# A change to a kernel

A Trainium2 kernel in raw Bass. Each change is traced through the code before it is run; then its result is given, and at the end why.

## The inputs

From the reference program:

~~~python
D_MODEL = 1024
BATCH = 1
SEQ = 256
DEPTH = 1
MEM_LEN = 256
D_MIX = D_MODEL
SSD_DIM = D_MIX // 2
SSD_HEAD_DIM = 64
SSD_HEADS = SSD_DIM // SSD_HEAD_DIM
SSD_GROUPS = 2
SSD_STATE = 64
CONV_K = 4
CHUNK = 128
SB_DIM = D_MIX - SSD_DIM
SB_HEAD_DIM = 64
SB_HEADS = SB_DIM // SB_HEAD_DIM
Q_BLOCK = 128
XA_HEADS = 4
XA_HEAD_DIM = 128
XA_DIM = XA_HEADS * XA_HEAD_DIM
D_FF = 4 * D_MODEL
EPS = 1e-5
GN = SSD_GROUPS * SSD_STATE
CONV_DIM = SSD_DIM + 2 * GN
IN_DIM = SSD_DIM + CONV_DIM + SSD_HEADS + 3 * SB_DIM
DEPTH_2 = 2
N_MIXERS = 2
N_CONV_LAYERS = (DEPTH_2 + N_MIXERS - 1) // N_MIXERS
N_NSA_LAYERS = DEPTH_2 // N_MIXERS
CONV_WIDTH = 31
N_HEADS = 16
HEAD_DIM = 64
N_KV = 4
GROUP = N_HEADS // N_KV
ROT_DIM = HEAD_DIM // 4
ROPE_THETA = 500000.0
CMP_LEN = 32
CMP_STRIDE = 16
CMP_HIDDEN = 256
SEL_LEN = 64
SEL_TOPK = 16
WINDOW = 512
D_FF_2 = 2816
FFN_CONV_WIDTH = 3
EPS_2 = 1e-6
PROJ_SIZES = (N_HEADS * HEAD_DIM,) + (N_KV * HEAD_DIM,) * 6 + (3 * N_HEADS,)
def setup_inputs(seed=0):
    out = dict(first_inputs(seed))
    for name, value in second_inputs(seed + 1).items():
        if name != "x":
            out[name + "_2"] = value
    return out
def setup_inputs(seed=0):
    import zlib
    import numpy as np
    out = dict(_drawn_inputs(seed))
    spreads = {}
    factors = {'conv_b': 3.416,
     'ssd_norm_g': 4.237,
     'sb_norm_g': 4.076,
     'norm_xa_g': 8.0,
     'norm_mem_g': 8.0,
     'norm_ff_g': 3.09,
     'conv_b_pw1_2': 3.88,
     'conv_ln_b_2': 4.075,
     'nsa_q_norm_2': 8.0,
     'nsa_kc_norm_2': 8.0,
     'nsa_ks_norm_2': 8.0,
     'nsa_kw_norm_2': 8.0,
     'nsa_pe_k_2': 8.0,
     'ffn_b_dw_2': 4.377}
    for name, (base, spread) in spreads.items():
        noise = np.random.default_rng([zlib.crc32(name.encode()), seed]).standard_normal(out[name].shape)
        drawn = base * np.exp(spread * noise) if base else spread * noise
        out[name] = __import__('jax').numpy.asarray(drawn.astype(out[name].dtype))
    for name, factor in factors.items():
        out[name] = (out[name] * factor).astype(out[name].dtype)
    return out
~~~

## The kernel

This version passes the check below. Parts that the changes do not touch are left out, as marked.

~~~python
from contextlib import ExitStack
import numpy as np
import concourse.bass as bass
from concourse import mybir
P = 128
T = 256
TT = T // P
D = 1024
KD = D // P
CH = 1024
RAW = 6
SPL = 4
# ... lines 13 to 22 left out
N_CMP = (T - 32) // 16 + 1
# ... lines 24 to 34 left out
START = {}
_n = 0
for _name, _count in LAYERS:
    START[_name] = _n
# ... lines 39 to 83 left out
def program(nc, x_d, mem_d, stream_d, vec_d, const_d, small_d, out_d):
    stack = ExitStack()
    with stack:
        def sb(name, shape, dt=F32, where=stack):
            return where.enter_context(nc.sbuf_tensor(name, shape, dt))
        sems = {}
        def sem(name):
            if name not in sems:
                sems[name] = stack.enter_context(nc.semaphore(name))
            return sems[name]
# ... lines 94 to 98 left out
        XH, XL = sb("XH", [P, KD, T], F32R), sb("XL", [P, KD, T], F32R)
# ... lines 100 to 111 left out
        EPS = sb("EPS", [P, 2])
        RST = sb("RST", [P, TT])
# ... lines 114 to 118 left out
        A = group([("XP", [P, 6, T + 4], F32), ("CV", [P, 6, T], F32), ("XB", [P, 6, T], F32),
                   ("ZT", [P, 4, T], F32), ("QT", [P, 4, T], F32), ("KT", [P, 4, T], F32),
                   ("V", [P, TT, 512], F32), ("MEM", [P, KD, T], F32),
                   ("MK", [P, 4, T], F32), ("MV", [P, TT, 512], F32),
                   ("DTR", [P, TT, 8], F32), ("DT", [P, TT, 8], F32), ("DTE", [P, TT, 8], F32), ("AN", [P, TT, 8], F32),
                   ("EAL", [P, 8], F32), ("ABC", [P, TT, 8, P], F32), ("MM0", [P, 8, P], F32),
# ... lines 125 to 149 left out
        GU, UH, UL, TA, APD, CA, SA, VA = (C[n] for n in ("GU", "UH", "UL", "TA", "AP_", "CA", "SA", "VA"))
        E = group([("HS", [P, 6, 2, T], F32),
                   ("QN", [P, 8, T], F32), ("QP", [P, 8, T], F32), ("KN", [P, 2, T], F32), ("KR", [P, 4, T], F32),
                   ("KCV", [P, 4, T], F32), ("CBUF", [P, 2, 4, T], F32),
# ... lines 154 to 160 stand in the diff
        acc = stack.enter_context(nc.psum_tensor("acc", [P, 2, 512], F32))
        big = stack.enter_context(nc.psum_tensor("big", [P, 4, 512], F32))
        mis = stack.enter_context(nc.psum_tensor("mis", [P, 2, 512], F32))
        raw_loaded = [sem(f"raw_loaded{i}") for i in range(RAW)]
        w_high, w_low, w_used = sem("w_high"), sem("w_low"), sem("w_used")
        acc_free = sem("acc_free")
# ... lines 167 to 169 left out
        dve_chain, act_chain, pool_chain = sem("dve_chain"), sem("act_chain"), sem("pool_chain")
        def vec(name, i=0):
            return VEC[:, VCOL[name] + i:VCOL[name] + i + 1]
        def gain(name, k):
            return vec(GAIN[name], 8 * int(name[-1]) + k if name[-2] == "_" else k)
        def x_count(name, k):
            return 8 * (PREP[name] - 1) + k + 1
        def con(name, a=0, b=None):
            w = dict(CONSTS)[name]
            return CON[:, CCOL[name] + a:CCOL[name] + (w if b is None else b)]
# ... lines 180 to 182 left out
        TILE = {}
        n = 0
        for name, count in [("xbc", 6), ("q", 4), ("k", 4), ("z", 4), ("v", 2), ("mem_k", 4), ("mem_v", 2),
                            ("w_out", 8), ("xq", 4), ("ff", FF_TILES), ("pw1", 16), ("pw2", 8),
                            ("ffn0", 2 * UP_TILES), ("nsa_kc", 2), ("nsa_vc", 2), ("nsa_ks", 2), ("nsa_kw", 2),
                            ("nsa_q", 2), ("ck_w1", 1), ("cv_w1", 1), ("nsa_q2", 6), ("nsa_v", 2), ("nsa_out", 8), ("ffn1", 2 * UP_TILES)]:
# ... lines 189 to 194 left out
        class Chain:
            def __init__(self, eng, sem_):
                self.eng, self.sem, self.base, self.k, self.turn, self.per = eng, sem_, 0, 0, None, 0
            def add(self, ins):
# ... lines 199 to 204 left out
            def link(self, ins):
                self.eng.wait_ge(self.sem, self.add(ins))
# ... lines 207 to 228 left out
        XSTAT = DSX[:, :].rearrange("p (s a t) -> p s a t", s=3, a=2)
# ... lines 230 to 247 left out
        def XO(h):
            return (mis[:, 1, 0:T], mis[:, 1, 0:T], acc[:, 0, 0:T], acc[:, 1, 0:T])[h]
        def XS(h):
            return acc[:, h % 2, :]
# ... lines 252 to 258 stand in the diff
        PCT = H1T
        SC, PC = (GY[:, i:i + 2, :].rearrange("p k (a n) -> p (k a) n", n=16) for i in (0, 2))
        HREP = GY[:, 4:6, :].rearrange("p s (h m) -> p s h m", h=2)
        HE = GY[:, 6:8, :]
        QR, RH, SH, LH, T1, T2 = (HS[:, i] for i in range(6))
# ... lines 264 to 268 left out
        NORMED = 12
        STEPS = 16
        def normed_chunk(n):
            return START["nsa_ks"] + n if n < 6 else START["nsa_q2"] + n - 6
        def normed_tile(n):
            return TILE["nsa_ks"] + n if n < 6 else TILE["nsa_q2"] + n - 6
        def pe_nsa(pe, tile, token_part, three, rstd_columns, chunk_ready, acc_ready):
            def head_sums(n):
# ... lines 277 to 285 stand in the diff
                    pe.wait_ge(sem("hrot_read"), n)
                x = KN[:, n % 2] if n < 4 else QN[:, n - 4]
                pe.matmul(mis[:, 1, 0:T], con("rope"), x, start=True, stop=True,
                          skip_group_check=True).then_inc(sem("rope_ps"), 1)
            for i in range(4):
                tile(START["nsa_kc"] + i, TILE["nsa_kc"] + i, XH, XL, base=(xl_ready, 8 * PREP["mix2_1"]) if i == 0 else None,
# ... lines 292 to 294 left out
            for tt in range(TT):
                for k in range(KD):
                    ins = pe.matmul(big[:, 3, 64 * tt:64 * tt + 48], G[:, k, tt * P:tt * P + P],
# ... lines 298 to 300 left out
            def compress():
                for kv in range(2):
# ... lines 303 to 305 left out
                    for i in range(4):
                        c = START["ck_w1"] + 4 * kv + i
                        chunk_ready(c)
                        for b in range(4):
                            kb = 4 * i + b
                            o = acc[0:60, t % 2, 0:T]
# ... lines 312 to 315 left out
                        ins.then_inc(w_used, 1)
            def turn_hidden():
                pe.wait_ge(sem("h1t_done"), 2)
                for i in range(4):
                    ins = pe.transpose(big[:, 0, P * i:P * i + 60], H1T[0:60, i // 2, P * (i % 2):P * (i % 2) + P],
                                       con("ident")[0:60, 0:60])
                ins.then_inc(sem("h1_ps"), 1)
            def compress_out():
                pe.wait_ge(sem("hrep_done"), 1)
                for ht in range(2):
                    ins = pe.matmul(big[:, 2, 0:60], small("ck_w2")[:, P * ht:P * ht + P], H1[:, ht, :], start=ht == 0,
                                    stop=ht == 1, skip_group_check=True)
                ins.then_inc(sem("kc_ps"), 1)
                for s_ in range(2):
                    for ht in range(2):
                        ins = pe.matmul(big[:, 1, P * s_:P * s_ + P], HREP[:, s_, ht, :],
# ... lines 332 to 334 left out
            def cmp_scores():
                pe.wait_ge(sem("kb_done"), 4)
                pe.wait_ge(sem("vb_done"), 1)
                pe.wait_ge(sem("hqn_done"), NORMED)
                for tt in range(TT):
                    for j in range(8):
                        ins = pe.matmul(big[:, tt, 32 * j:32 * j + P], QN[:, j, tt * P:tt * P + P], KB[:, j // 4, :],
                                        start=True, stop=True, skip_group_check=True)
                ins.then_inc(sem("sc_ps"), 1)
            for n in range(NORMED + 2):
                if n < NORMED:
# ... lines 346 to 371 stand in the diff
                    for e in range(2):
                        h = slice(64 * e, 64 * e + 64)
                        pe.matmul(big[:, 2 * br + e, o:o + n], QP[h, j, q], k[h, 0:n], start=o == 0, stop=True,
                                  skip_group_check=True)
# ... lines 376 to 379 left out
            def turn(i):
# ... lines 381 to 383 left out
                for e in range(2):
                    for b in range(3):
                        c = (b + 1) % 3
                        ins = pe.transpose(mis[:, e, c * P:c * P + P], PP(i)[:, e, b * P:b * P + P], con("ident"))
                ins.then_inc(sem("at_t"), 1)
            def outputs(i):
                j, br = i // 2, i % 2
                o = acc[:, j % 2, 0:T]
                if br == 0:
                    q = slice(32 * (j % 4), 32 * (j % 4) + 32)
# ... lines 394 to 397 left out
                    pe.matmul(o, VB[q, j // 4, :], PCT[q, j // 4, :], start=True, stop=False, skip_group_check=True)
                pe.wait_ge(sem("at_pt"), i + 1)
                for m in range(2):
                    for e in range(2):
                        v = 128 * (2 * (j // 4) + e) + 64 * br
                        ins = pe.matmul(o[64 * e:64 * e + 64, m * P:T], NV[:, m, v:v + 64],
# ... lines 404 to 406 left out
            def turn_compressed():
                pe.wait_ge(acc_free, TILE["nsa_out"])
                pe.wait_ge(sem("pc_done"), 1)
                for s_ in range(2):
                    for tt in range(TT):
                        ins = pe.transpose(acc[:, 1, s_ * T + tt * P:s_ * T + tt * P + P],
                                           PC.rearrange("p (t j) n -> p t (j n)", t=2)[:, tt, s_ * P:s_ * P + P],
                                           con("ident"))
                ins.then_inc(sem("pct_ps"), 1)
# ... lines 416 to 421 stand in the diff
                    turn_compressed()
                if i >= 4:
                    outputs(i - 4)
        def act_nsa(act, ch, sp, rstd):
            link = ch.link
            def square(n, ready):
                act.wait_ge(acc_free, ready)
# ... lines 429 to 439 stand in the diff
            for kv in range(2):
                for i in range(2):
                    sp.to(START["nsa_kc"] + 2 * kv + i + 1 + AHEAD)
                act.wait_ge(acc_free, TILE["nsa_kc"] + 2 * kv + 2)
# ... lines 444 to 448 left out
            def sigmoid(x):
                link(act.activation(x, x, ACT.Ln, bias=1.0))
                return act.activation(x, x, ACT.Exp, scale=-1.0)
            def z_high(kv):
                act.wait_ge(sem("zf_done"), kv + 1)
                act.activation(ZH[:, kv], ZF[:, kv], ACT.Copy).then_inc(sem("zh_done"), 1)
            for n in range(NORMED + 1):
                if n < NORMED:
                    sp.to(normed_chunk(n) + 1 + AHEAD)
# ... lines 458 to 463 stand in the diff
                    z_high(1)
                if n == 3:
                    act.wait_ge(sem("rsn_done"), 1)
                    act.wait_ge(sem("gate_ps"), 1)
                    for tt in range(TT):
                        last = ch.add(act.activation(GT[:, tt], big[:, 3, 64 * tt:64 * tt + 48], ACT.Exp,
                                                     scale=RSN[:, tt:tt + 1]))
                    act.wait_ge(act_chain, last)
                    sigmoid(GT[:, :, :]).then_inc(sem("gates"), 1)
                if n == 5:
                    sp.to(START["nsa_q2"] + AHEAD)
                    for kv in range(2):
# ... lines 476 to 484 stand in the diff
            sp.to(START["nsa_out"] + AHEAD)
            for i in range(STEPS + 5):
                if i < STEPS:
# ... lines 488 to 490 left out
                    for e in range(2):
                        for tt, (a, b) in ((1, (0, T)), (0, (T, P + T))):
                            ins = act.activation(PP(i)[:, e, a:b], big[:, 2 * (i % 2) + e, a:b], ACT.Exp,
                                                 bias=RM3[:, i % 3, e, 2 - 2 * tt:3 - 2 * tt],
                                                 accum_out=RM[:, i % 3, 0, 2 * e + tt:2 * e + tt + 1])
# ... lines 496 to 501 stand in the diff
                if i >= 6 and i % 2 == 0:
                    j = (i - 6) // 2
                    act.wait_ge(sem("at_o"), 2 * j + 2)
                    act.activation(YH[:, j], acc[:, j % 2, 0:T], ACT.Copy).then_inc(yh_ready, 1)
        def dve_nsa(dve, ch, sp, used, scaled, rstd_done):
            link = ch.link
            link(dve.tensor_scalar(GQ8[:, 0:1], vec("q_g"), 0.125, None, ALU.mult))
            link(dve.tensor_copy(IDR[:, :], con("ident")))
            dve.tensor_copy(NCR[:, :, :], con("neg_causal").unsqueeze(1).broadcast_to([P, 2, P])).then_inc(
                sem("consts_rounded"), 1)
            rstd_done("mix2_1")
            for i in range(4):
                used(START["nsa_kc"] + i)
                scaled(KCV[:, i], TILE["nsa_kc"] + i, wait=False)
                sp.to(START["nsa_kc"] + i + 1 + AHEAD)
            def normed(n):
                dve.wait_ge(sem("hrs_done"), n + 1)
                x = KN[:, n % 2] if n < 4 else QN[:, n - 4]
                g = vec("ks_g") if n < 2 else vec("kw_g") if n < 4 else GQ8[:, 0:1]
                dve.scalar_tensor_tensor(x, QR[:, n % 2], g, RH[:, n % 2], ALU.mult, ALU.mult).then_inc(sem("hqn_done"), 1)
            def rotated(n):
                x = KN[:, n % 2] if n < 4 else QN[:, n - 4]
                if n >= 6:
                    dve.wait_ge(sem("hp_done"), n - 5)
                dve.wait_ge(sem("hqn_done"), n + 1)
                link(dve.tensor_tensor(T1[:, n % 2], x, con("cos"), ALU.mult))
                dve.wait_ge(sem("rope_ps"), n + 1)
                dve.tensor_tensor(T2[:, n % 2], mis[:, 1, 0:T], con("sin"), ALU.mult).then_inc(sem("hrot_read"), 1)
                if n < 4:
                    dve.wait_ge(sem("hrot_read"), n + 1)
                    dve.tensor_tensor(KR[:, n], T1[:, n % 2], T2[:, n % 2], ALU.add).then_inc(sem("kr_done"), 1)
            def positions(kv):
                dve.wait_ge(sem(f"cbuf_loaded{kv}"), 64)
                pe_ = "pe_k" if kv == 0 else "pe_v"
                for a in range(2):
                    x = CBUF[:, kv, :, 16 * a:16 * a + 240].rearrange("p g (n b two) -> p b g n two", b=8, two=2)[:, :, :, :, 0]
                    v = VEC[:, VCOL[pe_] + 8 * a:VCOL[pe_] + 8 * a + 8].unsqueeze(2).unsqueeze(2).broadcast_to([P, 8, 4, N_CMP])
                    last = ch.add(dve.tensor_tensor(ZF[:, kv, 8 * a:8 * a + 8, :].rearrange("p b (g n) -> p b g n", g=4),
                                                    x, v, ALU.add))
                dve.wait_ge(dve_chain, last)
                dve.sem_inc(sem("zf_done"), 1)
            def gate_inputs():
                dve.wait_ge(sem("rst_ps"), 2)
                link(dve.tensor_copy(RST[:, :], big[:, 2, 0:2]))
                dve.tensor_scalar(RSN[:, :], RST[:, :], -1.0, None, ALU.mult).then_inc(sem("rsn_done"), 1)
            def hidden_tiles():
                for kv in range(2):
                    c, t = START["ck_w1"] + 4 * kv, TILE["ck_w1"] + kv
                    sp.to(c + 4 + AHEAD)
                    used(c + 3)
                    dve.tensor_copy(H1T[0:60, kv], acc[0:60, t % 2, 0:T]).then_inc(acc_free, 1)
            def hidden_turned():
# ... lines 554 to 556 left out
                ch.add(dve.tensor_copy(H1[:, :, :], h1[:, 0, :, 0:60]))
                for s_ in range(2):
                    for ht in range(2):
                        o = HREP[:, s_, ht, :].rearrange("p (i e n) -> p i e n", i=4, e=2)[:, :, :, 0:N_CMP]
                        x = h1[:, 1, ht, 30 * s_:30 * s_ + 30].rearrange("p (e n) -> p e n", e=2).unsqueeze(1).broadcast_to(
                            [P, 4, 2, N_CMP])
                        last = ch.add(dve.tensor_copy(o, x))
                dve.wait_ge(dve_chain, last)
                dve.sem_inc(sem("hrep_done"), 1)
            def compressed():
                dve.wait_ge(sem("kc_ps"), 1)
                dve.tensor_copy(KC[:, :], big[:, 2, 0:60]).then_inc(sem("kc_copied"), 1)
# ... lines 569 to 574 stand in the diff
                    used(normed_chunk(n))
                    if n >= 2:
                        dve.wait_ge(sem("hqn_done"), n - 1)
                        dve.wait_ge(sem("hsq_done"), n - 1)
                    scaled(QR[:, n % 2], normed_tile(n), wait=False)
                    sp.to(normed_chunk(n) + 1 + AHEAD)
                if n >= 2:
# ... lines 582 to 587 stand in the diff
                    gate_inputs()
                if 2 <= n <= 3:
                    kv = n - 2
                    dve.wait_ge(sem("zh_done"), kv + 1)
                    dve.tensor_tensor(ZL[:, kv], ZF[:, kv], ZH[:, kv].bitcast(F32),
# ... lines 593 to 595 left out
                if 6 <= n <= 7:
                    kv = n - 6
                    he = HE[0:60, kv]
                    dve.wait_ge(sem("h1_sigmoid"), kv + 1)
                    dve.tensor_tensor(H1T[0:60, kv], H1T[0:60, kv], he, ALU.mult).then_inc(sem("h1t_done"), 1)
                if n == 8:
# ... lines 602 to 630 stand in the diff
                gate = GT.rearrange("p t (h x) -> p (t h) x", x=3)[:, :, 0]
                link(dve.tensor_tensor(CM[:, 3, :], CM[:, 2, :], gate, ALU.mult))
# ... lines 633 to 647 stand in the diff
                    for c, (a, b) in ((0, (0, T)), (2, (T, P + T))):
                        dve.tensor_reduce(m[:, :, c], big[:, 2 * (i % 2):2 * (i % 2) + 2, a:b], AX, ALU.max,
# ... lines 650 to 656 stand in the diff
                    if i >= 5:
                        dve.wait_ge(sem("at_o"), i - 4)
                    dve.tensor_copy(PT[:, (i - 3) % 2], mis[:, :, 0:384]).then_inc(sem("at_pt"), 1)
                if i >= 6 and i % 2 == 0:
                    j = (i - 6) // 2
                    dve.wait_ge(yh_ready, Y_BASE["nsa"] + j + 1)
                    dve.tensor_tensor(YL[:, j], acc[:, j % 2, 0:T], YH[:, j].bitcast(F32), ALU.subtract).then_inc(yl_ready, 1)
        def pool_nsa(pool):
            for x in (KB[:, :, :], HREP[:, :, :, :], PC[:, :, :]):
                pool.memset(x, 0.0).then_inc(sem("nsa_zeros"), 1)
            for n in range(4, NORMED):
                pool.wait_ge(sem("hrot_read"), n + 1)
                pool.tensor_tensor(QP[:, n - 4], T1[:, n % 2], T2[:, n % 2], ALU.add).then_inc(sem("hp_done"), 1)
            for i in range(STEPS):
                j, br, g = i // 2, i % 2, RG[:, i % 3]
                inverse = RM[:, i % 3, 1, :].rearrange("p (e t) -> p e t", e=2)
                gate = GT.rearrange("p t (h x) -> p h t x", x=3)[:, 2 * j:2 * j + 2, :, 1 + br]
                pool.wait_ge(sem("at_inverse"), i + 1)
                if i == 0:
                    pool.wait_ge(sem("gates"), 1)
                for c, n, tt in ((0, 2, 1), (2, 1, 0)):
                    pool.tensor_tensor(g[:, :, c:c + n], inverse[:, :, tt:tt + 1].broadcast_to([P, 2, n]),
                                       gate[:, :, tt:tt + 1].broadcast_to([P, 2, n]), ALU.mult).then_inc(sem("at_rg"), 1)
# ... lines 680 to 713 left out
        def _(pe):
            def chunk_ready(c):
                pe.wait_ge(w_low, c + 1)
            def acc_ready(t):
                pe.wait_ge(acc_free, t - 1)
# ... lines 719 to 723 left out
            def even_products(c, n, bank=1):
                chunk_ready(c)
                for _ in range(n):
                    pe.matmul(mis[:, bank, 0:T], WH[:, c % SPL, 0:P], WH[:, c % SPL, 0:T], start=True, stop=True,
                              skip_group_check=True)
            def sum_square(name, k):
                n = SQ_COUNT.get(name, 8)
                pe.wait_ge(sq_ready, SQ_BASE[name] + k + 1)
                ins = pe.matmul(mis[:, 0, 0:T], ONES[:, :], SQ[:, k], start=k == 0, stop=k == n - 1,
# ... lines 733 to 748 left out
            def tile(c, t, hi, lo, base=None, slot=None, bank=None, first=False, norm=None, out=None):
# ... lines 750 to 754 left out
                for k in range(KD):
# ... lines 756 to 759 left out
                    if k == KD - 1:
                        ins.then_inc(w_used, 1)
                    if norm is not None:
                        sum_square(norm, k)
            def token_part(c0, t0, hi, lo, i, halves=range(2)):
                if i == 0 and 0 in halves:
                    acc_ready(t0)
                    acc_ready(t0 + 1)
                c = c0 + i
                if 0 in halves:
                    chunk_ready(c)
                for k in halves:
                    kk = 2 * i + k
                    wh, wl = (w[:, c % SPL, k * 512:k * 512 + 512] for w in (WH, WL))
                    for tt in range(TT):
                        o = acc[:, (t0 + tt) % 2, :]
                        xh, xl = (x[:, kk, tt * P:tt * P + P] for x in (hi, lo))
                        pe.matmul(o, xh, wh, start=kk == 0, stop=False, skip_group_check=True)
                        pe.matmul(o, xh, wl, start=False, stop=False, skip_group_check=True)
                        ins = pe.matmul(o, xl, wh, start=False, stop=kk == KD - 1, skip_group_check=True)
                if 1 in halves:
                    ins.then_inc(w_used, 1)
# ... lines 782 to 824 left out
            pe.transpose(big[:, 3, 256:384], XB[:, 4, 0:P], con("ident")).then_inc(sem("bt_ps"), 1)
# ... lines 826 to 905 left out
            def out_part(js, ks):
# ... lines 907 to 910 left out
                for k in ks:
                    pe.wait_ge(yl_ready, Y_BASE["mixer"] + k + 1)
                    for j in js:
                        ins = three(out_bank(j), (START["w_out"] + j) % SPL, k * P, YH[:, k], YL[:, k], k == 0, k == KD - 1)
                        if k == KD - 1:
                            ins.then_inc(w_used, 1)
# ... lines 917 to 947 left out
            def xa_scores(h):
                pe.wait_ge(acc_free, TILE["xq"] + h + 1)
# ... lines 950 to 972 left out
            def wide(c, slot, uh, ul, first, last):
# ... lines 974 to 979 left out
                ins.then_inc(w_used, 1)
# ... lines 981 to 1089 left out
        def _(act):
            ch = Chain(act, act_chain)
            link = ch.link
            def high(turn, per, cs):
                act.wait_ge(raw_loaded[cs % RAW], plus(turn, 16 * per // RAW, 16 * (cs // RAW + 1)))
                if cs >= SPL:
                    act.wait_ge(w_used, plus(turn, per, cs - SPL + 1))
                act.activation(WH[:, cs % SPL], WR[:, cs % RAW], ACT.Copy).then_inc(w_high, 1)
            sp = Splitter(high)
            def prep_one(name, k):
# ... lines 1100 to 1103 left out
                act.activation(XH[:, k], X[:, k], ACT.Copy, scale=gain(name, k)).then_inc(xh_ready, 1)
                act.activation(SQ[:, k], X[:, k], ACT.Square).then_inc(sq_ready, 1)
# ... lines 1106 to 1108 left out
            def rstd(name, out):
# ... lines 1110 to 1112 left out
                act.activation(out[:, :], LNV[:, :], ACT.Exp, scale=-0.5).then_inc(rstd_ready, 1)
            def y_high(stage, k):
                act.wait_ge(gy_ready, GY_BASE[stage] + k + 1)
                act.activation(YH[:, k], GY[:, k], ACT.Copy).then_inc(yh_ready, 1)
# ... lines 1117 to 1126 left out
            for k in range(KD):
                act.activation(SQ[:, k], MEM[:, k], ACT.Square).then_inc(sq_ready, 1)
# ... lines 1129 to 1138 left out
            act.wait_ge(acc_free, TILE["z"] + 4)
# ... lines 1140 to 1144 left out
            act.activation(DTE[:, :, :], DTE[:, :, :], ACT.Ln, bias=1.0).then_inc(sem("dte_done"), 1)
            sp.to(START["mem_k"] + 2 + AHEAD)
            act.wait_ge(sem("ds_in"), 1)
            act.activation(DS[:, :], DS[:, :], ACT.Exp).then_inc(sem("ds_done"), 1)
            act.wait_ge(sem("seg_ps"), 2)
            act.activation(EA[:, :, :], big[:, 2:4, :].rearrange("p a (h l) -> p (a h) l", h=4),
                           ACT.Exp).then_inc(sem("ea_done"), 1)
            def sb_soft(h):
# ... lines 1153 to 1158 left out
                act.activation(e, e, ACT.Ln, bias=1.0).then_inc(sem("sb_ln"), 1)
            def sb_exp(h):
                act.wait_ge(sem("sb_arg"), h + 1)
                w = SBW[:, h % 4, :]
                act.activation(w, w, ACT.Exp).then_inc(sem("sb_we"), 1)
            for c in range(TT):
                act.wait_ge(sem("seg_done"), 8 * c + 8)
                act.activation(SEG[c], SEG[c], ACT.Exp).then_inc(sem("seg_exp"), 1)
# ... lines 1167 to 1174 left out
            for p in range(4):
                act.wait_ge(sem("ys_done"), p + 1)
                act.activation(SQ[:, p], YS(p), ACT.Square).then_inc(sq_ready, 1)
# ... lines 1178 to 1195 left out
            for p in range(4):
                act.wait_ge(sem("os_done"), p + 1)
                act.activation(SQ[:, p], OS[:, p], ACT.Square).then_inc(sq_ready, 1)
# ... lines 1199 to 1206 left out
            def xa_exp(h):
                act.wait_ge(sem("xa_nm"), h + 1)
                for tt in range(TT):
                    ch.add(act.activation(SEG_P(h)[:, tt, :], XS(h)[:, tt * T:tt * T + T], ACT.Exp,
                                          bias=XSTAT[:, 0, h % 2, tt:tt + 1], accum_out=XSTAT[:, 1, h % 2, tt:tt + 1]))
                act.wait_ge(act_chain, ch.value())
                act.sem_inc(sem("xa_p"), 1)
            def xa_turned(h):
                act.wait_ge(sem("xa_t"), h + 1)
                act.activation(XPT(h).rearrange("p m t -> p (m t)"), mis[:, 0, :], ACT.Copy).then_inc(sem("xa_pt"), 1)
            def xa_high(h):
                act.wait_ge(sem("xa_o"), h + 1)
                act.activation(YH[:, h], XO(h), ACT.Copy).then_inc(yh_ready, 1)
# ... lines 1220 to 1231 left out
            def u_split(turn, per, us):
                act.wait_ge(gu_ready, plus(turn, per, us + 1))
                act.activation(UH[:, us % 2], GU[:, us % 2], ACT.Copy).then_inc(u_high, 1)
# ... lines 1235 to 1252 left out
            for k in range(KD):
                if k % 2 == 0:
                    act.wait_ge(sem("x_res"), k // 2 + 1)
                act.activation(SQ[:, k], X[:, k], ACT.Square).then_inc(sq_ready, 1)
# ... lines 1257 to 1269 left out
            for j in range(8):
                sp.to(C0 + 2 * j + 1 + AHEAD)
                act.wait_ge(acc_free, TILE["pw1"] + 2 * j + 1)
                act.activation(SG[:, j % 2], SG[:, j % 2], ACT.Sigmoid,
                               bias=vec("b_pw1", 2 * j)).then_inc(sem("gate_done"), 1)
# ... lines 1275 to 1277 left out
            for k in range(KD):
                act.wait_ge(sem("cx_centred"), k + 1)
                act.activation(SQ[:, k], CX[:, k], ACT.Square).then_inc(sq_ready, 1)
            rstd("ln", RS2)
            for k in range(KD):
                act.wait_ge(gy_ready, GY_BASE["pw2"] + k + 1)
                silu = ch.add(act.activation(GY[:, k], GY[:, k], ACT.Silu, bias=vec("ln_b", k), scale=vec("ln_g", k)))
                if k >= 1:
                    act.wait_ge(act_chain, silu - 1)
                    act.activation(YH[:, k - 1], GY[:, k - 1], ACT.Copy).then_inc(yh_ready, 1)
            act.wait_ge(act_chain, silu)
            act.activation(YH[:, KD - 1], GY[:, KD - 1], ACT.Copy).then_inc(yh_ready, 1)
# ... lines 1290 to 1328 left out
        def _(dve):
# ... lines 1330 to 1342 left out
            def used(c, turn=0, per=0):
                dve.wait_ge(w_used, plus(turn, per, c + 1))
            def scaled(out, ts, turn=0, per=0, wait=True):
                dve.tensor_tensor(out, acc[:, ts % 2, 0:T], RS[:, :], ALU.mult).then_inc(acc_free, 1)
                if wait:
                    dve.wait_ge(acc_free, plus(turn, per, ts + 1))
# ... lines 1349 to 1359 left out
            def residual(ts, k, name):
                dve.tensor_tensor(X[:, k], acc[:, ts % 2, 0:T], X[:, k], ALU.add).then_inc(x_ready, 1)
# ... lines 1362 to 1390 left out
            for j in range(4):
                used(START["q"] + j)
                t = TILE["q"] + j
                dve.scalar_tensor_tensor(QT[:, j], acc[:, t % 2, 0:T], 0.125, RS[:, :], ALU.mult,
                                         ALU.mult).then_inc(acc_free, 1)
# ... lines 1396 to 1398 left out
            for j in range(4):
                sp.to(START["k"] + j + 1 + AHEAD)
                used(START["k"] + j)
                dve.tensor_tensor(KT[:, j], acc[:, (TILE["k"] + j) % 2, 0:T], RS[:, :], ALU.mult).then_inc(acc_free, 1)
# ... lines 1403 to 1414 left out
            for tt in range(TT):
                dve.tensor_scalar(V[:, tt], acc[:, (TILE["v"] + tt) % 2, :], RST[:, tt:tt + 1], None,
                                  ALU.mult).then_inc(acc_free, 1)
# ... lines 1418 to 1433 left out
            def mem_key(j, ahead=True):
# ... lines 1435 to 1437 left out
                dve.tensor_copy(MK[:, j], acc[:, (TILE["mem_k"] + j) % 2, 0:T]).then_inc(acc_free, 1)
# ... lines 1439 to 1491 left out
            dve.tensor_copy(ST[:, :], mis[:, 0, 0:256]).then_inc(sem("ce_done"), 1)
# ... lines 1493 to 1501 left out
            for p in range(4):
                dve.scalar_tensor_tensor(XP[:, p, 0:T], XB[:, p], vec("d_skip", p),
                                         big[:, 2 + p // 2, (p % 2) * T:(p % 2) * T + T], ALU.mult,
                                         ALU.add).then_inc(sem("y_read"), 1)
# ... lines 1506 to 1511 left out
            def out_tile(p):
                dve.wait_ge(sem("sb_o"), p + 1)
                dve.tensor_copy(OS[:, p], mis[:, 1, 0:T]).then_inc(sem("os_done"), 1)
# ... lines 1515 to 1549 left out
            for tt in range(TT):
                dve.tensor_copy(MV[:, tt], acc[:, (TILE["mem_v"] + tt) % 2, :]).then_inc(acc_free, 1)
# ... lines 1552 to 1575 left out
            for j in range(2, KD):
                used(START["w_out"] + j)
                if j in (2, 3):
                    dve.tensor_tensor(X[:, j], big[:, j - 2, 0:T], X[:, j], ALU.add).then_inc(x_ready, 1)
# ... lines 1580 to 1583 left out
            def add_wide(c, layer, ready, count=1, norm=None):
# ... lines 1585 to 1587 left out
                for b in range(4):
# ... lines 1589 to 1593 left out
                    dve.tensor_tensor(x, big[:, b, :], x, ALU.add).then_inc(ready, count)
# ... lines 1595 to 1610 left out
            for i in range(XA_HEADS):
# ... lines 1612 to 1616 left out
                dve.scalar_tensor_tensor(QT[:, i], big[:, i, 0:T], float(P) ** -0.5, RS[:, :], ALU.mult,
                                         ALU.mult).then_inc(acc_free, 1)
# ... lines 1619 to 1680 left out
            def gated(j):
                dve.wait_ge(acc_free, TILE["pw1"] + 2 * j + 2)
# ... lines 1683 to 1685 left out
                dve.scalar_tensor_tensor(UPAD[:, j % UPS, CONV_W - 1:CONV_W - 1 + T], AT[:, j % 2], vec("b_pw1", 2 * j + 1), SG[:, j % 2],
                                         ALU.add, ALU.mult).then_inc(sem("up_ready"), 1)
# ... lines 1688 to 1696 left out
            def conv_out(j):
                dve.wait_ge(sem("taps_ps"), j + 1)
                dve.tensor_tensor(CX[:, j], big[:, j % 4, 0:T], CD[:, j % 2], ALU.add).then_inc(sem("cx_whole"), 1)
# ... lines 1700 to 1720 left out
            for j in range(KD):
                used(START["pw2"] + j)
                t = TILE["pw2"] + j
                dve.scalar_tensor_tensor(X[:, j], acc[:, t % 2, 0:T], vec("b_pw2", j), X[:, j], ALU.add,
                                         ALU.add).then_inc(x_ready, 1)
                after_residual(j, "ffn2_0")
                sp.to(START["pw2"] + j + 1 + AHEAD)
            def ffn(i):
                C0, T0 = START[f"ffn{i}"], TILE[f"ffn{i}"]
                base_u, base_s = FF_TILES + i * UP_TILES, i * UP_TILES
                def step(turn, js, ca):
# ... lines 1732 to 1744 left out
                    dve.scalar_tensor_tensor(CA[:, s], APD[:, s, 2:2 + T], w(2), CA[:, s], ALU.mult,
                                             ALU.add).then_inc(sem("fconv_done"), 1)
# ... lines 1747 to 1785 left out
        def _(pool):
# ... lines 1787 to 1803 left out
            pool.memset(EPS[:, 0:1], EPS1).then_inc(sem("ones_done"), 1)
            pool.memset(EPS[:, 1:2], EPS2).then_inc(sem("ones_done"), 1)
# ... lines 1806 to 1862 left out
def kernel(**inputs):
# ... lines 1864 to 1924 left out
    def by_tile(w):
# ... lines 1926 to 1928 left out
    smalls = np.concatenate([by_tile(dt), by_tile(gate_cols), by_tile(np.tile(a["nsa_ck_w2_2"][0], (1, 2))),
                             by_tile(np.tile(a["nsa_cv_w2_2"][0], (1, 2)))], axis=1)
# ... lines 1931 to 1942 left out
~~~

## The check

Each version is built for the chip and then run in the instruction-level simulator with its race detector on. The run must end, and the outputs must be finite and agree with the reference within bounds. A version can fail by a data race, a semaphore race, a deadlock, NaN or inf, wrong values, a read of memory that it has not written, or a refusal by the build. The simulator fills memory that was never written with NaN and refuses most reads of bytes that still belong to an earlier tile.

## Change 1, to the kernel above

~~~diff
--- before.py
+++ after.py
@@ -154,7 +154,7 @@
                    ("NV", [P, TT, 512], F32), ("GT", [P, TT, 48], F32), ("RSN", [P, TT], F32),
                    ("ZF", [P, 2, 16, 60], F32),
                    ("H1T", [P, 2, T], F32), ("H1", [P, 2, 60], F32), ("KB", [P, 2, P], F32),
-                   ("KC", [P, 60], F32), ("VB", [P, 2, P], F32), ("GQ8", [P, 2], F32),
+                   ("KC", [P, 60], F32), ("KS", [P, 2, 60], F32), ("VB", [P, 2, P], F32), ("GQ8", [P, 2], F32),
                    ("CM", [P, 4, 32], F32),
                    ("RM", [P, 3, 2, 4], F32), ("RM3", [P, 3, 2, 3], F32), ("RG", [P, 3, 2, 3], F32),
                    ("IDR", [P, P], F32R), ("NCR", [P, 2, P], F32R)])
@@ -252,7 +252,7 @@
         def XPT(h):
             return CV[:, 2 * (h % 2):2 * (h % 2) + 2, :]
         HS, QN, QP, KN, KR, KCV, CBUF, NV, GT = (E[n] for n in ("HS", "QN", "QP", "KN", "KR", "KCV", "CBUF", "NV", "GT"))
-        ZF, H1T, H1, KB, KC, VB, GQ8 = (E[n] for n in ("ZF", "H1T", "H1", "KB", "KC", "VB", "GQ8"))
+        ZF, H1T, H1, KB, KC, VB, GQ8, KS = (E[n] for n in ("ZF", "H1T", "H1", "KB", "KC", "VB", "GQ8", "KS"))
         ZH, ZL = (y.rearrange("p k t -> p (k t)")[:, 0:1920].rearrange("p (s b n) -> p s b n", s=2, b=16)
                   for y in (YH, YL))
         CM, RM, RM3, RG, RSN, IDR, NCR = (E[n] for n in ("CM", "RM", "RM3", "RG", "RSN", "IDR", "NCR"))
@@ -277,9 +277,12 @@
                 pe.wait_ge(sem("hsq_done"), n + 1)
                 if n >= 1:
                     pe.wait_ge(sem("hrs_done"), n)
-                w = T if n < NORMED else 60
-                pe.matmul(mis[:, 0, 0:w], con("block_ones"), SH[:, n % 2, 0:w], start=True, stop=True,
+                pe.matmul(mis[:, 0, 0:T], con("block_ones"), SH[:, n % 2, :], start=True, stop=True,
                           skip_group_check=True).then_inc(sem("hn_ps"), 1)
+            def compressed_sums():
+                pe.wait_ge(sem("kc_square"), 1)
+                pe.matmul(mis[:, 0, T:T + 60], con("block_ones"), KS[:, 0], start=True, stop=True,
+                          skip_group_check=True).then_inc(sem("kc_sum"), 1)
             def rotate(n):
                 pe.wait_ge(sem("hqn_done"), n + 1)
                 if n >= 1:
@@ -346,26 +349,27 @@
                     tile(normed_chunk(n), normed_tile(n), XH, XL)
                 else:
                     token_part(START["nsa_v"], TILE["nsa_v"], XH, XL, n - NORMED)
-                if n >= 1:
+                if 1 <= n <= NORMED:
                     head_sums(n - 1)
                 if n >= 2:
                     rotate(n - 2)
+                if n == 11:
+                    compressed_sums()
                 if n == 5:
                     compress()
                 if n == 8:
                     turn_hidden()
                 if n == 9:
                     compress_out()
+            cmp_scores()
             token_part(START["nsa_v"], TILE["nsa_v"], XH, XL, 2)
-            cmp_scores()
-            token_part(START["nsa_v"], TILE["nsa_v"], XH, XL, 3)
-            pe.wait_ge(sem("sc_in"), 1)
+            pe.wait_ge(sem("sc_read"), 1)
             pe.wait_ge(sem("consts_rounded"), 1)
-            pe.wait_ge(sem("hp_done"), 8)
             pe.wait_ge(sem("kr_done"), 4)
             def scores(i):
                 j, br = i // 2, i % 2
                 k = KR[:, 2 * br + j // 4, :]
+                pe.wait_ge(sem("hp_done"), j + 1)
                 if i >= 2:
                     pe.wait_ge(sem("at_exp"), i - 1)
                 for q, o, n in ((slice(P, T), 0, T), (slice(0, P), T, P)):
@@ -416,6 +420,8 @@
             for i in range(STEPS + 4):
                 if i < STEPS:
                     scores(i)
+                if i == 1:
+                    token_part(START["nsa_v"], TILE["nsa_v"], XH, XL, 3)
                 if 3 <= i <= STEPS + 2:
                     turn(i - 3)
                 if i == 3:
@@ -429,11 +435,14 @@
                 act.activation(SH[:, n % 2], QR[:, n % 2], ACT.Square).then_inc(sem("hsq_done"), 1)
             def head_rstd(n):
                 act.wait_ge(sem("hn_ps"), n + 1)
-                w = T if n < NORMED else 60
-                link(act.activation(LH[:, n % 2, 0:w], mis[:, 0, 0:w], ACT.Ln, bias=EPS[:, 1:2], scale=1.0 / 64))
+                link(act.activation(LH[:, n % 2], mis[:, 0, 0:T], ACT.Ln, bias=EPS[:, 1:2], scale=1.0 / 64))
                 if n >= 2:
                     act.wait_ge(sem("hqn_done"), n - 1)
-                act.activation(RH[:, n % 2, 0:w], LH[:, n % 2, 0:w], ACT.Exp, scale=-0.5).then_inc(sem("hrs_done"), 1)
+                act.activation(RH[:, n % 2], LH[:, n % 2], ACT.Exp, scale=-0.5).then_inc(sem("hrs_done"), 1)
+            def compressed_rstd():
+                act.wait_ge(sem("kc_sum"), 1)
+                link(act.activation(KS[:, 1], mis[:, 0, T:T + 60], ACT.Ln, bias=EPS[:, 1:2], scale=1.0 / 64))
+                act.activation(KS[:, 1], KS[:, 1], ACT.Exp, scale=-0.5).then_inc(sem("kc_rs"), 1)
             act.preload_act_table_set("natural_log_exp_and_others")
             sp.to(START["nsa_kc"] + 1 + AHEAD)
             rstd("mix2_1", RS)
@@ -458,6 +467,11 @@
                     square(n, normed_tile(n) + 1)
                 if n >= 1:
                     head_rstd(n - 1)
+                if n == 10:
+                    act.wait_ge(sem("kc_copied"), 1)
+                    act.activation(KS[:, 0], KC[:, :], ACT.Square).then_inc(sem("kc_square"), 1)
+                if n == 12:
+                    compressed_rstd()
                 if n == 1:
                     z_high(0)
                 if n == 2:
@@ -476,9 +490,6 @@
                         act.wait_ge(acc_free, TILE["ck_w1"] + kv + 1)
                         link(act.activation(HE[0:60, kv], H1T[0:60, kv], ACT.Exp, scale=-1.0))
                         sigmoid(HE[0:60, kv]).then_inc(sem("h1_sigmoid"), 1)
-            act.wait_ge(sem("kc_copied"), 1)
-            act.activation(SH[:, NORMED % 2, 0:60], KC[:, :], ACT.Square).then_inc(sem("hsq_done"), 1)
-            head_rstd(NORMED)
             sp.to(START["nsa_v"] + 2 + 4)
             act.wait_ge(sem("sc_in"), 1)
             act.activation(SC[:, :, 0:N_CMP], SC[:, :, 0:N_CMP], ACT.Exp).then_inc(sem("sc_exp"), 1)
@@ -496,6 +507,12 @@
                             if (e, tt) != (1, 0):
                                 ch.add(ins)
                     ins.then_inc(sem("at_exp"), 1)
+                if i == 1:
+                    act.wait_ge(w_used, START["nsa_v"] + 4)
+                    act.wait_ge(sem("rsn_done"), 1)
+                    for tt in range(TT):
+                        act.activation(NV[:, tt, 0:512], acc[:, (TILE["nsa_v"] + tt) % 2, :], ACT.Copy,
+                                       scale=RST[:, tt:tt + 1]).then_inc(acc_free, 1)
                 if i == 3:
                     act.wait_ge(sem("pct_ps"), 1)
                     act.activation(PCT.rearrange("p s t -> p (s t)"), acc[:, 1, :], ACT.Copy).then_inc(sem("pct_done"), 1)
@@ -569,6 +586,15 @@
                 dve.wait_ge(sem("vb_ps"), 1)
                 dve.tensor_tensor(VB[:, :, :], big[:, 1, 0:T].rearrange("p (s d) -> p s d", s=2),
                                   con("v_mask").unsqueeze(1).broadcast_to([P, 2, P]), ALU.mult).then_inc(sem("vb_done"), 1)
+            def compressed_keys():
+                dve.wait_ge(sem("kc_rs"), 1)
+                dve.wait_ge(sem("kc_copied"), 1)
+                for s_ in range(2):
+                    for e in range(2):
+                        h, g = slice(64 * e, 64 * e + 64), 2 * s_ + e
+                        dve.scalar_tensor_tensor(KB[h, s_, 16 * e:16 * e + N_CMP], KC[h, 15 * g:15 * g + 15], vec("kc_g")[h],
+                                                 KS[h, 1, 15 * g:15 * g + 15], ALU.mult,
+                                                 ALU.mult).then_inc(sem("kb_done"), 1)
             positions(0)
             for n in range(NORMED + 2):
                 if n < NORMED:
@@ -582,6 +608,8 @@
                     rotated(n - 2)
                 if 1 <= n <= NORMED:
                     normed(n - 1)
+                if n == NORMED:
+                    compressed_keys()
                 if n == 0:
                     positions(1)
                 if n == 1:
@@ -602,29 +630,27 @@
                     hidden_turned()
                 if n == 9:
                     compressed()
-            dve.wait_ge(sem("hrs_done"), NORMED + 1)
-            dve.wait_ge(sem("kc_copied"), 1)
-            for s_ in range(2):
-                for e in range(2):
-                    h, g = slice(64 * e, 64 * e + 64), 2 * s_ + e
-                    dve.scalar_tensor_tensor(KB[h, s_, 16 * e:16 * e + N_CMP], KC[h, 15 * g:15 * g + 15], vec("kc_g")[h],
-                                             RH[h, NORMED % 2, 15 * g:15 * g + 15], ALU.mult,
-                                             ALU.mult).then_inc(sem("kb_done"), 1)
             sp.to(START["nsa_v"] + 2 + 4)
             dve.wait_ge(sem("sc_ps"), 1)
             s_all = SC[:, :, 0:N_CMP]
             by_tile = s_all.rearrange("p (t h) n -> p t h n", t=2)
             mask = lambda name: con(name).rearrange("p (t n) -> p t n", t=2)[:, :, 0:N_CMP].unsqueeze(2).broadcast_to(
                 [P, 2, 16, N_CMP])
-            link(dve.tensor_tensor(by_tile, big[:, 0:2, 0:T].rearrange("p t (h n) -> p t h n", h=16)[:, :, :, 0:N_CMP],
-                                   mask("cmp_neg"), ALU.add))
+            dve.tensor_tensor(by_tile, big[:, 0:2, 0:T].rearrange("p t (h n) -> p t h n", h=16)[:, :, :, 0:N_CMP],
+                              mask("cmp_neg"), ALU.add).then_inc(sem("sc_read"), 1)
+            dve.wait_ge(sem("sc_read"), 1)
             link(dve.tensor_reduce(CM[:, 0, :], s_all, AX, ALU.max))
             link(dve.tensor_tensor(s_all, s_all, CM[:, 0, :].unsqueeze(2).broadcast_to([P, 32, N_CMP]), ALU.subtract))
             dve.sem_inc(sem("sc_in"), 1)
+            def inverse(i):
+                r = RM[:, i % 3]
+                dve.wait_ge(sem("at_exp"), i + 1)
+                dve.reciprocal(r[:, 1, :], r[:, 0, :]).then_inc(sem("at_inverse"), 1)
             def compressed_softmax():
                 dve.wait_ge(sem("sc_exp"), 1)
                 link(dve.tensor_tensor(by_tile, by_tile, mask("cmp_01"), ALU.mult))
                 link(dve.tensor_reduce(CM[:, 1, :], s_all, AX, ALU.add))
+                inverse(0)
                 link(dve.tensor_scalar(CM[:, 1, :], CM[:, 1, :], 1e-30, None, ALU.max))
                 link(dve.reciprocal(CM[:, 2, :], CM[:, 1, :]))
                 dve.wait_ge(sem("gates"), 1)
@@ -633,15 +659,8 @@
                 dve.tensor_tensor(PC[:, :, 0:N_CMP], s_all, CM[:, 3, :].unsqueeze(2).broadcast_to([P, 32, N_CMP]),
                                   ALU.mult).then_inc(sem("pc_done"), 1)
             for i in range(STEPS + 5):
-                if 2 <= i <= STEPS + 1:
-                    r = RM[:, (i - 2) % 3]
-                    dve.wait_ge(sem("at_exp"), i - 1)
-                    dve.reciprocal(r[:, 1, :], r[:, 0, :]).then_inc(sem("at_inverse"), 1)
-                if i == 2:
-                    used(START["nsa_v"] + 3)
-                    for tt in range(TT):
-                        dve.tensor_scalar(NV[:, tt, 0:512], acc[:, (TILE["nsa_v"] + tt) % 2, :], RST[:, tt:tt + 1],
-                                          None, ALU.mult).then_inc(acc_free, 1)
+                if 3 <= i <= STEPS + 1:
+                    inverse(i - 2)
                 if i < STEPS:
                     dve.wait_ge(sem("at_s"), i + 1)
                     m = RM3[:, i % 3]
@@ -650,7 +669,7 @@
                                           negate=True).then_inc(sem("at_nm"), 1)
                 if i == 1:
                     compressed_softmax()
-                if i == 3:
+                if i == 8:
                     sp.to(START["nsa_out"] + AHEAD)
                 if 3 <= i <= STEPS + 2:
                     dve.wait_ge(sem("at_t"), i - 2)
~~~

### Trace

1. Hunks in order.
- E gains `KS` [P,2,60] F32, 480 bytes per partition, and its name is unpacked.
- PE: `head_sums` loses the 60-wide case. `compressed_sums` writes `mis[:,0,T:T+60]`, waits `kc_square` and raises `kc_sum`.
- PE loop: head sums stop at n=12 and `compressed_sums` runs at n=11. `cmp_scores` precedes token part 2. `sc_in` becomes `sc_read`, and `hp_done` is waited per score. Token part 3 follows `scores(1)`.
- ACT: `head_rstd` narrows. `compressed_rstd` runs at n=12 and the `KC` square at n=10. `NV` is evacuated from acc at i=1.
- DVE: `compressed_keys` moves to n=12 and `sc_read` is added. `inverse(0)` sits inside the softmax, and inverses 1 to 15 run at i=3 to 17. The `NV` block goes away, and the `nsa_out` split moves from i=3 to i=8.

2. `KS` first. Its writers are ACT `Square` into `KS[:,0]`, `Ln` into `KS[:,1]`, then `Exp` in place after `link`. Readers wait: PE on `kc_square`, DVE on `kc_rs`. Every byte is written before it is read. The SBUF total cannot be formed from the printed lines, and the growth is small.

3. Does the compressed chain deadlock? DVE n=7 completes `h1t_done`=2, and PE n=8 transposes. DVE n=8 raises `hrep_done`, PE n=9 raises `kc_ps`, and DVE n=9 raises `kc_copied`. ACT n=10 waits for that and raises `kc_square`. PE n=11 takes it. ACT n=12 waits `hn_ps`>=12 from PE n=12, then `kc_sum` from PE n=11. DVE n=12 waits `kc_rs`. PE n=12 needs `acc_free` from DVE n=11 for token part 0, not from DVE n=12. No cycle exists. The last `rotate(11)` at PE n=13 waits `hqn_done`>=12, and `normed(11)` stands before `compressed_keys` on DVE.

4. Do the counts survive? `hsq_done` and `hrs_done` now end at 12. Their waits of 13 went with `head_sums(12)`, `head_rstd(12)` and the old DVE block. `kb_done` still reaches 4.

5. Which accesses share `mis` bank 0? At PE n=11, `head_sums(10)` writes `mis[:,0,0:T]` and raises `hn_ps` to 11. Its gate was `hrs_done`>=10, so ACT's read for head 9 is finished. Next comes `rotate(9)` in bank 1, waiting `hqn_done`>=10. Then `compressed_sums` writes columns 256 to 315 of bank 0, waiting only `kc_square`>=1.
ACT raised `kc_square` at n=10, after `head_rstd(9)`. At n=11 ACT runs `square(11)`, then `head_rstd(10)`, which waits `hn_ps`>=11 and reads `mis[:,0,0:T]`. That value was raised before the compressed matmul.

6. Does anything order those two? The ACT read waits for nothing after `head_sums(10)`. The matmul's waits reach back only to `hrs_done`=10, through `hqn_done`=10. `hrs_done`=11 is first awaited by `head_sums(11)` at n=12, too late. So a PE write and an ACT read of one bank, all four quadrants, are unordered. Disjoint columns do not help: the Trainium skill's PSUM page says any two engines on the same bank and quadrant at once collide, and tells the author to guard by bank rather than address.
Under likely timing the matmul is over before ACT's `Ln`, since ACT first needs DVE's `scaled(11)` and its own square. The order is accidental, not enforced. By bytes alone there would be no overlap.

7. The neighbours of that bank: `head_sums(11)` writes after `hrs_done`=11. ACT's `compressed_rstd` read follows `head_rstd(11)`, which waited for `hn_ps`=12, and no later head sum exists. The start flag of `head_sums(11)` clears bits, not the data in columns 256 to 315, and those columns are a finished single matmul. The values stay right.

8. Scores in banks 0 and 1: `cmp_scores` writes them, and the DVE mask-add reads and raises `sc_read` on that instruction. PE waits for it before `scores(0)`. Later softmax steps use only SBUF. `scores(1)` takes banks 2 and 3. The `KC` copy out of bank 2 is finished through `kc_copied` and the `kb_done` chain.

9. `hp_done`>=j+1 in `scores(i)` covers `QP[:,j]`, written for n=j+4. At j=7 it is 8, as before. Whether `PP` shares bytes with `T1` or `T2`, which Pool may still read at `scores(0)`, lies in lines left out and is not judged.

10. `NV` on ACT: token part 3 raises `w_used` to START["nsa_v"]+4, and ACT waits for that. `scores(0)` and `scores(1)` need no `at_exp`, so PE reaches the token part. `RST` is complete, because it is linked before the instruction raising `rsn_done`. `Copy` with a [P,1] scale is also how `prep_one` runs. If the ACT split before the loop needs token part 3, PE can still deliver it. The two `acc_free` increments follow all DVE ones, since token part 0 waited `acc_free` for both tiles. PE's `turn_compressed` waits `acc_free`>=TILE["nsa_out"] before touching acc or `outputs(0)` reading `NV`.

11. Inverses: `inverse(0)` waits `at_exp`>=1, which ACT raises at i=0 after `at_nm`. DVE raised that at its i=0, and `sc_exp` precedes ACT's loop. At i=3 comes `inverse(1)`, at i=10 `inverse(8)`, at i=17 `inverse(15)`: sixteen in order. Pool's waits of i+1 match. `RM` slot 0 is rewritten at ACT i=3, after `at_nm` raised on DVE well behind `inverse(0)` and its links.

12. The DVE split at i=8 only delays low halves of `nsa_out`. PE's attention loop needs no such chunk in the printed lines.

13. Weighing: waits, counts and values hold. The one fault found is the missing order between `compressed_sums` and ACT's `Ln` of head 10 in `mis` bank 0. It exists on every schedule as a missing edge, though the overlap itself is only possible. The forecast is a reported race on that bank, with real room for a pass if disjoint columns are judged by bytes or by actual overlap.

Verdict before the run: it fails with a data race (chance of passing: 45 in 100).

### Result

The version failed with a data race.

~~~text
PsumBankConflict: PSUM bank conflict (core 0): Activation READ(mis) and the earlier PE WRITE(mis) both use PSUM bank 6, partitions 0-31, and nothing orders them: the earlier instruction is PE instruction #5761 and engine Activation is only synchronized with PE instructions through #5759.
Prior Instruction I-4869 :  PE Matmult wait:S[kc_square]>=1 out=[dt.float32@mis_set+256:[[1024, 128], [1, 60]]] in=[dt.float32@KS_set:[[120, 128], [1, 60]], dt.float32@CON_set+640:[[1760, 128], [1, 128]]] start_tensor_calc=True stop_tensor_calc=True tile_size=(128, 128) tile_position=(0, 0)  update:S[kc_sum]++1
Current Instruction I-7650 : ACT Activation wait:S[hn_ps]>=11 out=[dt.float32@HS_set+1536:[[3072, 128], [1, 256]]] in=[dt.float32@mis_set:[[1024, 128], [1, 256]], dt.float32@EPS_set+1:[[2, 128], [1, 1]], 0.015625, 0] func=ActivationFunctionType.Ln  update:S[act_chain]++1
~~~

## Trying a fix

Step 6 found this: I-4869, the `kc_sum` matmul, and I-7650, the `Ln` waiting `hn_ps`>=11, share PSUM bank 6 (`mis` bank 0) unordered. The matmul must await `hrs_done`>=11, the end of that read; waiting in `compressed_sums` keeps its early place.

~~~diff
--- before.py
+++ after.py
@@ -282,4 +282,5 @@
             def compressed_sums():
                 pe.wait_ge(sem("kc_square"), 1)
+                pe.wait_ge(sem("hrs_done"), NORMED - 1)
                 pe.matmul(mis[:, 0, T:T + 60], con("block_ones"), KS[:, 0], start=True, stop=True,
                           skip_group_check=True).then_inc(sem("kc_sum"), 1)
~~~

ACT raises the eleventh `hrs_done` after its linked `Ln` of head 10, so the read is finished. It needs only `tile` and `head_sums(10)`, both ahead of the new wait on PE, so no cycle appears. The twelfth increment follows `head_sums(11)`, after the wait. The remaining risk is the weaker `hp_done` wait: `PP` is defined in lines left out, and if it shares bytes with `T1` or `T2` a second race may show. Chance of passing: 77 in 100.

The patched version failed with a data race.

~~~text
RaceCondition: Single-core race (core 0)
WRITE(HS) without proper synchronization with prior op READ(HS) which is Pool instruction #124, but this WRITE is only synchronized with Pool instructions through #123.
Prior Instruction I-10595 :  PL TensorTensor wait:S[hrot_read]>=11 out=[dt.float32@QP_set+1536:[[2048, 128], [1, 256]]] in=[dt.float32@HS_set+2048:[[3072, 128], [1, 256]], dt.float32@HS_set+2560:[[3072, 128], [1, 256]]] op=AluOpType.add  update:S[hp_done]++1
Current Instruction I-7695 : ACT Activation out=[dt.float32@HS_set+1920:[[3072, 128], [1, 256]], dt.float32@RM_set+19:[[24, 128], [1, 1]]] in=[dt.float32@big_set+512:[[2048, 128], [1, 256]], dt.float32@RM3_set+15:[[18, 128], [1, 1]], 1, 0] func=ActivationFunctionType.Exp  update:S[act_chain]++1
~~~

### A second try, on top of the first

The bank conflict is gone; a fault that it hid now shows. I-7695 writes `HS` elements 1920 to 2175. `T1` is `HS[:, 4]`, from 2048, so 128 overlap `T1[:, 0]`, read by Pool for n=10 (`QP` offset 1536, j=6). `RM` offset 19 puts the write in `RM` slot 2: the Exp at i=2, e=1. `scores(2)` waits only `hp_done`>=2, and DVE's `rotated(11)` waited 6; n=10 raises 7. The change from one wait of 8 to `j + 1` set it off, since it guarded `QP` but not `PP`. Pool's n=11 reads the next slot, where a later `PP` likely lies. A repair must finish all eight sums before the third Exp. Waiting at `scores(2)` also covers DVE's later `PT` writes, and leaves `scores(0)` and `scores(1)` early.

~~~diff
--- before.py
+++ after.py
@@ -371,5 +371,5 @@
                 j, br = i // 2, i % 2
                 k = KR[:, 2 * br + j // 4, :]
-                pe.wait_ge(sem("hp_done"), j + 1)
+                pe.wait_ge(sem("hp_done"), 1 if i < 2 else NORMED - 4)
                 if i >= 2:
                     pe.wait_ge(sem("at_exp"), i - 1)
~~~

ACT's Exp at i=2 follows `at_nm`, DVE's reductions and PE's `scores(2)`, so the eighth `hp_done` now precedes it. Pool's sums need only `hrot_read` up to 12, raised before DVE's attention loop, so the wait cannot close a cycle. The first two Exps evidently wrote lower `HS` bytes without a report. What remains open is a later fault behind this one, in `NV` on ACT, the interleaved token part or the later split. Chance of passing: 80 in 100.

The patched version passed the check.

The run confirms that both waits together close the two reported faults; it was not run on a chip. This cures both, holding PE until ACT's head 10 is done and giving up overlap of later scores with Pool's last sums. "It needs only `tile` and `head_sums(10)`" is false: `head_rstd(10)` also waits `hqn_done`>=9. "All eight sums before the third Exp" exceeds the message, which needs seven; the eighth, like `PT`, guesses at left-out lines. That the first two Exps wrote lower `HS` bytes is also inferred: the definition of `PP` is left out, and the lack of a report does not show it.

## Why change 1 failed

The rule for the first fault is in the message and in the Trainium skill's PSUM page: order two engines by bank and quadrant, not by address. If the accesses coincide on a chip, that page gives `PSUM_COLLISION` and mostly wrong read data; whether they coincide was not run. The old kernel wrote the compressed sum, its `head_sums(12)`, only after waiting `hrs_done`>=12.

The second fault is in SBUF, where the rule goes by bytes: where a buffer takes over another's storage, the shared bytes may be written only after the last access to their old contents on any engine. For Pool's reads, one wait for `hp_done`>=8 before `scores(0)` gave that to every `PP` write.

The trace in hindsight. Steps 5 and 6 decided the first message, naming the very pair in it. Step 6's remark on likely timing is a guess that the message does not test. The result settles that disjoint columns do not exempt a shared bank.

Step 9 asked the right question about the second fault and left it open, because the bytes of `PP` are left out. It looked at `scores(0)`; the second message puts the overlap at i=2. Its count for `QP[:, j]` holds, but the old wait also guarded `T1`. Step 13 is therefore wrong that the waits hold: it closed a question that step 9 had left open. Step 4 has a slip that changes nothing: the old `head_rstd(12)` waited for `hn_ps`>=13, not for `hsq_done` or `hrs_done` at 13. Step 12 also rested on printed lines alone for the delayed `nsa_out` split; the patched version keeps that delay and passed.

To carry over. When a new matmul is put in spare columns of a PSUM bank in use, check that it is ordered against every access by another engine to that bank in the same quadrants, reads and writes alike: the earlier ones must end before it, and the later ones must wait for it. When a wait is weakened to what one buffer needs, check which other buffers it guarded through shared bytes.
